# Order, slot assignment and hand-over schedule of the individually multiplied rows in the second FFN matmul, plus a small clean-up of the ordering state in `trunk`

A Trainium2 kernel in Tile, reviewed for correctness before it was run.

## The reference

~~~python
import math
import jax, jax.numpy as jnp
from jax import lax
import numpy as np
D_MODEL = 1024
BATCH = 1
SEQ = 512
DEPTH = 2
N_MIXERS = 4
RMS_EPS = 1e-6
LN_EPS = 1e-5
NEG_INF = -1e30
BIG = 1e9
D_FF = -(-8 * D_MODEL // (3 * 256)) * 256
CONV_WIDTH = 31
NSA_HEAD_DIM = 64
NSA_HEADS = D_MODEL // NSA_HEAD_DIM
NSA_KV_GROUPS = 4
NSA_CMP_BLOCK = 32
NSA_CMP_STRIDE = 16
NSA_SLC_BLOCK = 64
NSA_TOP_N = 16
NSA_LOCAL_BLOCKS = 2
NSA_WINDOW = 512
NSA_Q_CHUNK = 32
NSA_PROJ = NSA_HEADS * NSA_HEAD_DIM + 6 * NSA_KV_GROUPS * NSA_HEAD_DIM + 3 * NSA_HEADS
ROPE_THETA = 500000.0
ROPE_DIMS = NSA_HEAD_DIM // 4
S5_GROUP = 16
S5_STATE = 64
S5_N_GROUPS = D_MODEL // S5_GROUP
POOL_WINDOWS = (2, 4, 8, 16)
POOL_GROUP = D_MODEL // len(POOL_WINDOWS)
kernel_name = 'hybrid_conv_nsa_s5_pool_trunk'
def _n_layers_of(m):
    return (DEPTH - m + N_MIXERS - 1) // N_MIXERS
def rmsnorm(x, g):
    xf = x.astype(jnp.float32)
    y = xf * lax.rsqrt(jnp.mean(xf * xf, axis=-1, keepdims=True) + RMS_EPS)
    return (y * g.astype(jnp.float32)).astype(x.dtype)
def partial_rope(x, positions):
    half = ROPE_DIMS // 2
    inv_freq = ROPE_THETA ** (-jnp.arange(half, dtype=jnp.float32) / half)
    ang = positions.astype(jnp.float32)[:, None] * inv_freq[None, :]
    cos, sin = jnp.cos(ang), jnp.sin(ang)
    xr = x[..., :ROPE_DIMS].astype(jnp.float32)
    x1, x2 = xr[..., :half], xr[..., half:]
    rot = jnp.concatenate([x1 * cos - x2 * sin, x2 * cos + x1 * sin], axis=-1)
    return jnp.concatenate([rot.astype(x.dtype), x[..., ROPE_DIMS:]], axis=-1)
def masked_softmax(s, mask):
    s = jnp.where(mask, s.astype(jnp.float32), NEG_INF)
    return jax.nn.softmax(s, axis=-1) * mask.astype(jnp.float32)
def swiglu_ffn(h, w_in, w_out):
    gate, up = jnp.split(h @ w_in, 2, axis=-1)
    return (jax.nn.silu(gate) * up) @ w_out
def conformer_conv_module(h, w_in, b_in, w_dw, b_dw, ln_g, ln_b, w_out):
    a, g = jnp.split(h @ w_in + b_in, 2, axis=-1)
    u = a * jax.nn.sigmoid(g)
    u = lax.conv_general_dilated(
        u, w_dw[:, None, :].astype(u.dtype), window_strides=(1,),
        padding=[(CONV_WIDTH - 1, 0)], dimension_numbers=('NWC', 'WIO', 'NWC'),
        feature_group_count=D_MODEL) + b_dw
    uf = u.astype(jnp.float32)
    mu = jnp.mean(uf, axis=-1, keepdims=True)
    var = jnp.mean(jnp.square(uf - mu), axis=-1, keepdims=True)
    uf = (uf - mu) * lax.rsqrt(var + LN_EPS) * ln_g.astype(jnp.float32) + ln_b.astype(jnp.float32)
    u = jax.nn.silu(uf).astype(h.dtype)
    return u @ w_out
def nsa_attention(h, positions, w_in, q_gain, k_gain, cmp_pos, cmp_w1, cmp_b1, cmp_w2, w_out):
    bsz, seq, _ = h.shape
    H, G, dh = NSA_HEADS, NSA_KV_GROUPS, NSA_HEAD_DIM
    R = H // G
    qd, kvd = H * dh, 6 * G * dh
    proj = h @ w_in
    q = proj[..., :qd].reshape(bsz, seq, H, dh).transpose(0, 2, 1, 3)
    kv = proj[..., qd:qd + kvd].reshape(bsz, seq, 3, 2, G, dh).transpose(2, 3, 0, 4, 1, 5)
    gates = jax.nn.sigmoid(proj[..., qd + kvd:].astype(jnp.float32)).reshape(bsz, seq, 3, H)
    q = partial_rope(rmsnorm(q, q_gain), positions)
    k = partial_rope(rmsnorm(kv[:, 0], k_gain[:, None, None, None, :]), positions)
    v = kv[:, 1]
    n_cmp = (seq - NSA_CMP_BLOCK) // NSA_CMP_STRIDE + 1
    blk_idx = np.arange(n_cmp)[:, None] * NSA_CMP_STRIDE + np.arange(NSA_CMP_BLOCK)[None, :]
    kv_c = jnp.stack([k[0], v[0]])
    blocks = kv_c[:, :, :, blk_idx, :] + cmp_pos[:, None, None, None]
    flat = blocks.reshape(2, bsz, G, n_cmp, NSA_CMP_BLOCK * dh)
    hid = jax.nn.gelu(jnp.einsum('cbgnf,cfe->cbgne', flat, cmp_w1) + cmp_b1[:, None, None, None, :])
    comp = jnp.einsum('cbgne,cef->cbgnf', hid, cmp_w2)
    k_cmp, v_cmp = comp[0], comp[1]
    cmp_end = jnp.asarray(blk_idx[:, -1])
    n_sel = seq // NSA_SLC_BLOCK
    top_n = min(NSA_TOP_N, n_sel)
    c_start = np.arange(n_cmp) * NSA_CMP_STRIDE
    c_end = c_start + NSA_CMP_BLOCK - 1
    s_start = np.arange(n_sel) * NSA_SLC_BLOCK
    s_end = s_start + NSA_SLC_BLOCK - 1
    overlap = jnp.asarray(((c_start[:, None] <= s_end[None, :]) &
                           (c_end[:, None] >= s_start[None, :])).astype(np.float32))
    k_slc, v_slc = k[1], v[1]
    pad = ((0, 0), (0, 0), (NSA_WINDOW, 0), (0, 0))
    k_win, v_win = jnp.pad(k[2], pad), jnp.pad(v[2], pad)
    scale = dh ** -0.5
    sel_offsets = jnp.arange(NSA_SLC_BLOCK)
    blk_ids = jnp.arange(n_sel)
    gather = jax.vmap(jax.vmap(lambda arr, idx: arr[idx]))
    def chunk(c):
        q0 = c * NSA_Q_CHUNK
        t = q0 + jnp.arange(NSA_Q_CHUNK)
        qc = lax.dynamic_slice_in_dim(q, q0, NSA_Q_CHUNK, axis=2).reshape(bsz, G, R, NSA_Q_CHUNK, dh)
        s_c = jnp.einsum('bgrqd,bgnd->bgrqn', qc, k_cmp) * scale
        p_c = masked_softmax(s_c, cmp_end[None, :] <= t[:, None])
        o_c = jnp.einsum('bgrqn,bgnd->bgrqd', p_c, v_cmp)
        imp = jnp.einsum('bgrqn,ns->bgqs', p_c, overlap)
        cur = t // NSA_SLC_BLOCK
        valid = blk_ids[None, :] <= cur[:, None]
        forced = (blk_ids[None, :] == 0) | (blk_ids[None, :] >= cur[:, None] - (NSA_LOCAL_BLOCKS - 1))
        score = jnp.where(valid, jnp.where(forced, BIG, imp), -BIG)
        _, sel = lax.top_k(score, top_n)
        tok = (sel[..., None] * NSA_SLC_BLOCK + sel_offsets).reshape(bsz, G, -1)
        k_s = gather(k_slc, tok).reshape(bsz, G, NSA_Q_CHUNK, top_n * NSA_SLC_BLOCK, dh)
        v_s = gather(v_slc, tok).reshape(bsz, G, NSA_Q_CHUNK, top_n * NSA_SLC_BLOCK, dh)
        tok = tok.reshape(bsz, G, 1, NSA_Q_CHUNK, top_n * NSA_SLC_BLOCK)
        s_s = jnp.einsum('bgrqd,bgqkd->bgrqk', qc, k_s) * scale
        p_s = masked_softmax(s_s, tok <= t[:, None])
        o_s = jnp.einsum('bgrqk,bgqkd->bgrqd', p_s, v_s)
        kw = lax.dynamic_slice_in_dim(k_win, q0, NSA_Q_CHUNK + NSA_WINDOW, axis=2)
        vw = lax.dynamic_slice_in_dim(v_win, q0, NSA_Q_CHUNK + NSA_WINDOW, axis=2)
        kpos = q0 - NSA_WINDOW + jnp.arange(NSA_Q_CHUNK + NSA_WINDOW)
        rel = t[:, None] - kpos[None, :]
        mask_w = (rel >= 0) & (rel < NSA_WINDOW) & (kpos[None, :] >= 0)
        s_w = jnp.einsum('bgrqd,bgkd->bgrqk', qc, kw) * scale
        p_w = masked_softmax(s_w, mask_w)
        o_w = jnp.einsum('bgrqk,bgkd->bgrqd', p_w, vw)
        g = lax.dynamic_slice_in_dim(gates, q0, NSA_Q_CHUNK, axis=1)
        g = g.transpose(2, 0, 3, 1).reshape(3, bsz, G, R, NSA_Q_CHUNK, 1)
        return g[0] * o_c + g[1] * o_s + g[2] * o_w
    o = lax.map(chunk, jnp.arange(seq // NSA_Q_CHUNK))
    o = o.transpose(1, 0, 4, 2, 3, 5).reshape(bsz, seq, H * dh)
    return o.astype(h.dtype) @ w_out
def _linear_recurrence(e1, e2):
    a1, b1 = e1
    a2, b2 = e2
    return a1 * a2, a2 * b1 + b2
def s5_ssm(h, lam_re, lam_im, log_step, b_re, b_im, c_re, c_im, d_skip, w_glu, b_glu):
    bsz, seq, _ = h.shape
    f32 = jnp.float32
    lam = lax.complex(lam_re.astype(f32), lam_im.astype(f32))
    step = jnp.exp(log_step.astype(f32))[:, None]
    lam_bar = jnp.exp(lam * step)
    b_bar = ((lam_bar - 1.0) / lam)[:, :, None] * lax.complex(b_re.astype(f32), b_im.astype(f32))
    c_mat = lax.complex(c_re.astype(f32), c_im.astype(f32))
    def run_sequence(u):
        ug = u.astype(f32).reshape(seq, S5_N_GROUPS, S5_GROUP)
        bu = jnp.einsum('gpc,sgc->sgp', b_bar, ug)
        a = jnp.broadcast_to(lam_bar, bu.shape)
        _, states = lax.associative_scan(_linear_recurrence, (a, bu), axis=0)
        return jnp.einsum('gcp,sgp->sgc', c_mat, states).real.reshape(seq, D_MODEL)
    y = lax.map(run_sequence, h) + d_skip.astype(f32) * h.astype(f32)
    y = jax.nn.gelu(y).astype(h.dtype)
    a, g = jnp.split(y @ w_glu + b_glu, 2, axis=-1)
    return a * jax.nn.sigmoid(g)
def multiscale_pool(h, w_grp, scale):
    bsz, seq, _ = h.shape
    f32 = jnp.float32
    hf = h.astype(f32)
    csum = jnp.concatenate([jnp.zeros((bsz, 1, D_MODEL), f32), lax.cumsum(hf, axis=1)], axis=1)
    t = jnp.arange(seq)
    outs = []
    for gi, win in enumerate(POOL_WINDOWS):
        lo, hi = gi * POOL_GROUP, (gi + 1) * POOL_GROUP
        start = jnp.maximum(t + 1 - win, 0)
        cnt = (t + 1 - start).astype(f32)[None, :, None]
        pooled = (csum[:, 1:, lo:hi] - csum[:, start, lo:hi]) / cnt - hf[:, :, lo:hi]
        outs.append(jnp.einsum('bsc,cd->bsd', pooled, w_grp[gi].astype(f32)))
    return (jnp.concatenate(outs, axis=-1) * scale.astype(f32)).astype(h.dtype)
def setup_inputs(seed: int = 0) -> dict:
    key = jax.random.key(seed)
    keys = iter(jax.random.split(key, 64))
    f32 = jnp.float32
    def nrm(shape, s):
        return jax.random.normal(next(keys), shape, f32) * s
    nA, nB, nC, nD = [_n_layers_of(m) for m in range(N_MIXERS)]
    D, F = D_MODEL, D_FF
    H, G, dh, L = NSA_HEADS, NSA_KV_GROUPS, NSA_HEAD_DIM, NSA_CMP_BLOCK
    Gs, P, C = S5_N_GROUPS, S5_STATE, S5_GROUP
    inv2 = math.sqrt(0.5)
    return {
        'x': nrm((BATCH, SEQ, D), 1.0),
        'positions': jnp.arange(SEQ, dtype=jnp.int32),
        'norm_mix': 1.0 + nrm((DEPTH, D), 0.02),
        'norm_ffn': 1.0 + nrm((DEPTH, D), 0.02),
        'ffn_w_in': nrm((DEPTH, D, 2 * F), D ** -0.5),
        'ffn_w_out': nrm((DEPTH, F, D), F ** -0.5),
        'conv_w_in': nrm((nA, D, 2 * D), D ** -0.5),
        'conv_b_in': nrm((nA, 2 * D), 0.02),
        'conv_w_dw': nrm((nA, CONV_WIDTH, D), CONV_WIDTH ** -0.5),
        'conv_b_dw': nrm((nA, D), 0.02),
        'conv_ln_g': 1.0 + nrm((nA, D), 0.02),
        'conv_ln_b': nrm((nA, D), 0.02),
        'conv_w_out': nrm((nA, D, D), D ** -0.5),
        'nsa_w_in': nrm((nB, D, NSA_PROJ), D ** -0.5),
        'nsa_q_gain': 1.0 + nrm((nB, dh), 0.02),
        'nsa_k_gain': 1.0 + nrm((nB, 3, dh), 0.02),
        'nsa_cmp_pos': nrm((nB, 2, L, dh), 0.02),
        'nsa_cmp_w1': nrm((nB, 2, L * dh, dh), (L * dh) ** -0.5),
        'nsa_cmp_b1': nrm((nB, 2, dh), 0.02),
        'nsa_cmp_w2': nrm((nB, 2, dh, dh), dh ** -0.5),
        'nsa_w_out': nrm((nB, H * dh, D), (H * dh) ** -0.5),
        's5_lam_re': jnp.full((nC, Gs, P), -0.5, f32),
        's5_lam_im': jnp.broadcast_to(math.pi * jnp.arange(P, dtype=f32), (nC, Gs, P)),
        's5_log_step': jax.random.uniform(next(keys), (nC, Gs), f32, math.log(1e-3), math.log(1e-1)),
        's5_b_re': nrm((nC, Gs, P, C), inv2 * C ** -0.5),
        's5_b_im': nrm((nC, Gs, P, C), inv2 * C ** -0.5),
        's5_c_re': nrm((nC, Gs, C, P), inv2 * P ** -0.5),
        's5_c_im': nrm((nC, Gs, C, P), inv2 * P ** -0.5),
        's5_d': nrm((nC, D), 0.5),
        's5_w_glu': nrm((nC, D, 2 * D), D ** -0.5),
        's5_b_glu': nrm((nC, 2 * D), 0.02),
        'pool_w': nrm((nD, len(POOL_WINDOWS), POOL_GROUP, POOL_GROUP), POOL_GROUP ** -0.5),
        'pool_scale': 1.0 + nrm((nD, D), 0.05),
    }
def reference(x, positions, norm_mix, norm_ffn, ffn_w_in, ffn_w_out,
              conv_w_in, conv_b_in, conv_w_dw, conv_b_dw, conv_ln_g, conv_ln_b, conv_w_out,
              nsa_w_in, nsa_q_gain, nsa_k_gain, nsa_cmp_pos, nsa_cmp_w1, nsa_cmp_b1, nsa_cmp_w2, nsa_w_out,
              s5_lam_re, s5_lam_im, s5_log_step, s5_b_re, s5_b_im, s5_c_re, s5_c_im, s5_d, s5_w_glu, s5_b_glu,
              pool_w, pool_scale):
    for i in range(DEPTH):
        m, j = i % N_MIXERS, i // N_MIXERS
        h = rmsnorm(x, norm_mix[i])
        if m == 0:
            y = conformer_conv_module(h, conv_w_in[j], conv_b_in[j], conv_w_dw[j], conv_b_dw[j],
                                      conv_ln_g[j], conv_ln_b[j], conv_w_out[j])
        elif m == 1:
            y = nsa_attention(h, positions, nsa_w_in[j], nsa_q_gain[j], nsa_k_gain[j], nsa_cmp_pos[j],
                              nsa_cmp_w1[j], nsa_cmp_b1[j], nsa_cmp_w2[j], nsa_w_out[j])
        elif m == 2:
            y = s5_ssm(h, s5_lam_re[j], s5_lam_im[j], s5_log_step[j], s5_b_re[j], s5_b_im[j],
                       s5_c_re[j], s5_c_im[j], s5_d[j], s5_w_glu[j], s5_b_glu[j])
        else:
            y = multiscale_pool(h, pool_w[j], pool_scale[j])
        x = x + y.astype(x.dtype)
        h = rmsnorm(x, norm_ffn[i])
        x = x + swiglu_ffn(h, ffn_w_in[i], ffn_w_out[i]).astype(x.dtype)
    return x
_drawn_inputs = setup_inputs
def setup_inputs(seed=0):
    import zlib
    import numpy as np
    out = dict(_drawn_inputs(seed))
    spreads = {}
    factors = {'norm_mix': 3.831,
     'norm_ffn': 2.992,
     'conv_b_in': 4.181,
     'conv_ln_g': 3.724,
     'conv_ln_b': 4.288,
     'nsa_q_gain': 8.0,
     'nsa_k_gain': 8.0,
     'nsa_cmp_pos': 25.082,
     'nsa_cmp_b1': 24.722}
    for name, (base, spread) in spreads.items():
        noise = np.random.default_rng([zlib.crc32(name.encode()), seed]).standard_normal(out[name].shape)
        drawn = base * np.exp(spread * noise) if base else spread * noise
        out[name] = __import__('jax').numpy.asarray(drawn.astype(out[name].dtype))
    for name, factor in factors.items():
        out[name] = (out[name] * factor).astype(out[name].dtype)
    return out
~~~

## The kernel before

This version deadlocked:

~~~text
DeadlockException: Deadlock detected!
Tile r22_490_5317 (needed by I-5318, InstDMACopy from kernel.py::774) is waiting for a slot of tag 'r22' of pool 'sw' (bufs=2); all of that tag's slots are held by r22_432_4495, r22_449_4624.
Tile wr66_5177 (needed by I-5178, InstDMACopy from kernel.py::201) is waiting for a slot of tag 'wr' of pool 'wp' (bufs=3); all of that tag's slots are held by wr63_5047, wr64_5095, wr65_5138.
Tile posf_5108 (needed by I-5110, InstTensorCopy from kernel.py::124) is waiting for a slot of tag 'sq' of pool 'tp' (bufs=2); all of that tag's slots are held by pos_5069, y_453_4655.
If the tiles on a line above must be live at the same time, raise bufs= for their tag or give some of them another tag.
  line 1889, in kernel: with tile.TileContext(nc, schedule_with_timeline_sim=True) as tc:
~~~

Parts that the change does not touch are left out, as marked.

~~~python
import math
from contextlib import ExitStack
import numpy as np
import concourse.bass as bass
import concourse.tile as tile
from concourse import mybir
from concourse._compat import with_exitstack
F32 = mybir.dt.float32
F32R = mybir.dt.float32r
BF16 = mybir.dt.bfloat16
I32 = mybir.dt.int32
AF = mybir.ActivationFunctionType
ALU = mybir.AluOpType
AX = mybir.AxisListType
PSUM = bass.MemoryType.PSUM
P = 128
T = 512
D = 1024
NK = 8
FF = 2816
NF = 22
DH = 64
TAPS = 31
NCMP = 31
NEG = -1e30
RMS_EPS = 1e-6
LN_EPS = 1e-5
SCALE = DH ** -0.5
V_NM0, V_NF0, V_NM1, V_NF1 = 0, 8, 16, 24
V_BA, V_BG, V_BDW, V_LNG, V_LNB = 32, 40, 48, 56, 64
V_QG, V_KG, V_CB = 72, 73, 76
V_INVF, V_SGN, V_ISR, V_NISR = 78, 79, 80, 81
NVEC = 82
C_ID = 0
C_CADD = 128
C_CMUL = C_CADD + 256
NCST = C_CMUL + 128
N_MASK = 0
N_VM = 128
N_SEL = N_VM + 256
N_ST = N_SEL + 64
N_E = N_ST + 12
NNSA = N_E + 768
DVE_CONV = (0, 1)
PE_CONV = (2, 3, 4, 5, 6, 7)
LN_ORDER = (0, 1)
BAND_BUFS = 3
LOADED = 3
SPLIT = {7: 2}
EH = 2
TAPS_AT = {2: (2, 4), 3: (3, 5), 4: (3, 5), 5: (3, 5), 6: (7, 3, 3), 7: (4, 6, 3), 8: (4, 2)}
NLN = len(LN_ORDER)
PH_B = 48
NPH = PH_B + 8 * len(PE_CONV)
WARM0 = 10
WARMS = {"t": 8, "r": 9}
SUM_V = (0, 3)
QV_ORDER = (0, 1, 2, 3, 4, 5, 6, 7, 8, 9)
VW = (304, 256)
NSA_HOOKS = ("2", "3", "4", "5", "6", "7a", "b", "l")
LATE = {2: (2, 2), 3: (3, 3, 4), 4: (4, 5), 5: (5, 6), 6: (6, 7), 7: (7,)}
BESIDE = {
# ... lines 63 to 65 left out
    5: {"b": "r3 w i1 f0", 3: "s0123", 5: "y0 e0"},
    6: {"b": "r4 w f1", 4: "s45 ak", 5: "y1", 6: "e1", 7: "tk"},
    7: {"b": "ck w", 5: "bk r5"},
    8: {2: "n0 n1 mv w r6", 6: "N2 N3"},
    9: {"b": "x2 x3 d2 w r7", 4: "N4 N5 x4 x5"},
    10: {"b": "r8 w k2 d4", 2: "m0 h0", 4: "s6789 a0", 7: "t0"},
    11: {"b": "c0 w", 5: "b0 r9 i0"},
    12: {1: "q0 q1 w m0q r10", 5: "yc"},
    13: {1: "q2 q3 w r11 k4", 5: "p0", 6: "p1"},
}
V_BESIDE = (
    (("w r12", "st0", "p2m", "sABCD a1"), ("w sa", "t1", "r13 c1", ""), ("w", "", "", "")),
    (("ga", "w", "s0", "s1 b1"), ("", "s2 s3 w", "gb s4 l", "s5 st1"), ("s6 l", "s7 l", "sc cu", "")))
EVAC_V = ((1, 3), ())
V_BANK = (2, 3, 0, 1)
STK_P = (0,)
FILL = ("tr0 P1.0  P1.1 P1.2  P1.3 P1.4  n4 P1.5+d3  k3+P2.0 n5  P2.1+d5 P2.2  P2.3 P2.4  k5 P2.5  n6 n7+P3.0  "
        "P3.1 P3.2  P3.3 P3.4  wd P3.5  w0 -  w1").split()
SQB = 4
Q2B = 4
NREG = 4
NST = NF - NREG
NB = 7
EARLY = 3
SROWS = tuple(range(3, 11))
RROWS = tuple(f for f in range(NF) if f not in SROWS)
NR = len(RROWS)
NOUT = NK // 2
NALL = NST + NOUT
ROW_SLOT = {11: "gah", 12: "gal", 13: "S2", 14: "gbh", 15: "gbl", 16: "gah", 17: "gal", 18: "S2", 19: "gbh", 20: "gbl"}
ROW_AT = {1: (21, 11), 2: (12,), 3: (13,), 4: (14,), 5: (15,), 6: (16,), 7: (17,), 8: (18,), 9: (19,), 10: (20,)}
RAW_AT = {2: 0, 4: 1, 6: 2, 8: 3}
SUM_AT = {3: 0, 5: 1, 7: 2, 9: 3}
FINISHED = 2
TABLES_AT = {8: 0, 9: 1, 10: 2, 11: 3, 12: 4}
ROW_ORDER = {0: (0, 1, 2, 3, 4), NR - 1: (0, 1, 2, 7, 5, 6, 3, 4)}
OUT_N = 256
EDGE = 24
APART = 16
ASIDE = 32
BEFORE_SW = 24
SKEW = 4
def _two_pi_pieces():
    rest, out = 2.0 * math.pi, []
    for _ in range(4):
        e = math.floor(math.log2(rest))
        q = 2.0 ** (e - 4)
        piece = math.floor(rest / q) * q
        out.append(piece)
        rest -= piece
    out.append(float(np.float32(rest)))
    return out
class Ordered:
    def __init__(self, tc, eng, on):
        self.tc, self.eng, self.on = tc, eng, on
    def __getattr__(self, name):
# ... lines 122 to 131 left out
def trunk(ctx: ExitStack, tc: tile.TileContext, A, out):
    order = [False]
    nc = Engines(tc, order)
    cst = ctx.enter_context(tc.tile_pool(name="cst", bufs=1))
    ctx.enter_context(tc.tile_pool(name="edge", bufs=1, side="right")).tile([P, EDGE], F32, name="edge")
    xp = ctx.enter_context(tc.tile_pool(name="xp", bufs=1))
    wp = ctx.enter_context(tc.tile_pool(name="wp", bufs=3))
    tp = ctx.enter_context(tc.tile_pool(name="tp", bufs=2))
    hx = [ExitStack()]
    hps = [hx[0].enter_context(tc.tile_pool(name="hp", bufs=1, reuse_waits="tile"))]
# ... lines 142 to 158 left out
            add("fw_s", l * 4 + i, 1024)
        n = 2 * (NREG - 2) + NST
        for i in range(n):
            add("fw_in", l * n + i, 1024)
        for j in range(NR):
            add("fw_or", l * NR + j, 1024)
        for i in range(NOUT):
            add("fw_op", l * NOUT + i, 1024)
    add_ffn(0)
    for i in range(4):
        add("nw_s", i, 1024)
    for i in range(4):
        add("nw_k", i, 1024)
    for z in QV_ORDER:
        if z < 8:
            add("nw_q", z, 1024)
        else:
            w = VW[z - 8]
            add(f"nw_v{z - 8}a", 0, 3 * w)
            add(f"nw_v{z - 8}a", 1, 3 * w)
            add(f"nw_v{z - 8}b", 0, 2 * w)
    for i in range(8):
        add("nw_o", i, 1024)
    add_ffn(1)
    raws, split, los = {}, {}, set()
    pin, last = {}, {}
    def after(a, b):
        if b is not None:
            tc.add_manual_dep(a.ins, b.ins.name, mybir.DependencyInfo(
                mybir.DependencyClass.NoSync, mybir.DependencyReason.DATA), reason="order")
        return a
    state = {"next": 0, "end": 18}
    hold = [False]
    def held(ins):
        return tc.keep_in_program_order(ins) if hold[0] else ins
    def parted(ins):
        return ins if hold[0] == "pe" else held(ins)
    def w_dma(i):
        if i in raws or i >= len(units):
            return
        ap, cols = units[i]
        t = wp.tile([P, 1024], F32, tag="wr", name=f"wr{i}")
        nc.sync.dma_start(t[:, :cols], ap)
        raws[i] = t
    def w_hi(i):
        if i in split or i >= len(units):
            return
        w_dma(i)
        cols = units[i][1]
        hi = wp.tile([P, 1024], F32R, tag="wh", name=f"wh{i}", bufs=2)
        lo = wp.tile([P, 1024], F32R, tag="wl", name=f"wl{i}", bufs=2)
        parted(after(nc.scalar.activation(hi[:, :cols], raws[i][:, :cols], AF.Copy), pin.get(AF)))
        split[i] = (hi, lo)
    def w_lo(i=None):
        i = state["next"] if i is None else i
        if i in los or i not in split:
            return
        cols = units[i][1]
        hi, lo = split[i]
        parted(after(nc.vector.tensor_tensor(lo[:, :cols], raws[i][:, :cols], hi[:, :cols], ALU.subtract), pin.get(ALU)))
        los.add(i)
    def next_w(ahead=True):
# ... lines 221 to 229 left out
    zb = cst.tile([P, P], BF16, name="zb")
    nc.vector.memset(zb, 0.0)
    dummy = cst.tile([P, 8], F32, name="dummy")
    nc.scalar.activation(dummy[:, :1], zb[:, :1], AF.Copy)
    vec = cst.tile([P, NVEC], F32, name="vec")
    nc.sync.dma_start(vec, A["vec"])
    x = [xp.tile([P, T], F32, tag=f"x{m}", name=f"x{m}") for m in range(NK)]
# ... lines 237 to 241 left out
    cb = cx0.enter_context(tc.tile_pool(name="cb", bufs=1, side="right"))
    ph = cb.tile([P, NPH], F32, name="ph")
    wdw = cb.tile([P, NK * TAPS + EDGE + ASIDE], F32, name="wdw")[:, :NK * TAPS]
    wtab = cb.tile([P, len(PE_CONV) - LOADED, 320], F32, name="wtab")
    i16 = cb.tile([P, 16], F32, name="i16")
    cc = cst.tile([P, NCST], F32, name="cc")
# ... lines 248 to 253 left out
    ones1 = cst.tile([P, 1], F32, name="ones1")
    nc.gpsimd.memset(ones1, 1.0 / D)
    onesb = cst.tile([P, P], F32, name="onesb")
    nc.gpsimd.memset(onesb, 1.0 / D)
    halfpi = cst.tile([P, 1], F32, name="halfpi")
    nc.gpsimd.memset(halfpi, math.pi / 2)
    def mm3(ps, wh, wl, xh, xl, first, last):
        held(nc.tensor.matmul(ps, wh, xh, start=first, stop=False))
        held(nc.tensor.matmul(ps, wh, xl, start=False, stop=False))
        held(nc.tensor.matmul(ps, wl, xh, start=False, stop=last))
    def rsqrt(pool, a, rows, n, tag, eng=None):
        yt = pool.tile([rows, 2 * n], F32, tag=tag, name=nm("rsy"), bufs=1)
# ... lines 266 to 284 left out
    def split_x(m, gcol):
        hh[m] = hps[0].tile([P, T], F32R, tag=f"hh{m}", name=nm(f"hh{m}"))
        hl[m] = hps[0].tile([P, T], F32R, tag=f"hl{m}", name=nm(f"hl{m}"))
# ... lines 288 to 290 left out
    def sum_x(m, acc, eng=None, on_v=False):
        sq = acc if m == 0 else tp.tile([P, T], F32, tag="sq", name=nm("sq"))
# ... lines 293 to 303 left out
    def new_acc():
        return tp.tile([P, T], F32, tag="acc", name=nm("acc"), bufs=1)
    msq = [None]
    def norm_a(acc, pool, tag):
        ps = pool.tile([P, T], F32, tag=tag, name=nm("ssq"))
        for t in range(4):
            held(nc.tensor.matmul(ps[:, t:t + 1], acc[:, t * P:(t + 1) * P], ones1, start=True, stop=True))
        a = cst.tile([P, 4], F32, tag="ra", name=nm("ra"))
# ... lines 312 to 314 left out
    def norm_b(r, pool, tag):
        ps2 = pool.tile([P, T], F32, tag=tag, name=nm("rbc"))
# ... lines 317 to 319 left out
        R = tp.tile([P, T], F32, tag="Rb", name=nm("Rb"), bufs=1)
        nc.scalar.activation(R, ps2, AF.Copy)
        return R
    def proj_start(pool, tag, xh, xl, hooks=None, pre=None, into=None):
        hooks = hooks or {}
        pss = [] if into is None else into
        pss.extend(pool.tile([P, T], F32, tag=tag, name=nm("pp")) for _ in range(4))
        if pre:
            pre(0)
        for i in range(4):
            wh, wl = next_w()
            for k2 in range(2):
# ... lines 332 to 334 left out
                if k == 0 and pre:
                    for w, z in ((wh, xh), (wl, xh), (wh, xl)):
                        for m in range(4):
                            held(nc.tensor.matmul(pss[m], w[:, m * P:(m + 1) * P], z[0], start=w is wh and z is xh,
                                                  stop=False))
                for m in range(4 if k or not pre else 0):
                    c = slice(k2 * T + m * P, k2 * T + (m + 1) * P)
                    mm3(pss[m], wh[:, c], wl[:, c], xh[k], xl[k], k == 0, k == NK - 1)
# ... lines 343 to 349 left out
    def proj_tile(pool, tag, xh=None, xl=None, mid=None):
        xh, xl = xh or hh, xl or hl
        ps = pool.tile([P, T], F32, tag=tag, name=nm("pp"))
# ... lines 353 to 361 left out
    def conv_module():
        acc = new_acc()
        with ExitStack() as cx:
            cp = cx.enter_context(tc.tile_pool(name="cp", bufs=1, side="right"))
            ct = cx.enter_context(tc.tile_pool(name="ct", bufs=2, side="right"))
            pa = cx.enter_context(tc.tile_pool(name="pa", bufs=1, space=PSUM))
            px = ExitStack()
            pm = px.enter_context(tc.tile_pool(name="pm", bufs=4, space=PSUM))
            pc = px.enter_context(tc.tile_pool(name="pc", bufs=2, space=PSUM))
            warm(pc.tile([P, T], F32, tag="pc", name="warm"), WARM0)
            u = [cp.tile([P, 32 + T], F32, tag=f"u{i}", name=f"u{i}") for i in range(NK)]
# ... lines 373 to 377 left out
            def load_band(j):
                t = cp.tile([P, 320, 16], F32, tag="bd", bufs=BAND_BUFS, name=f"bd{j}")
# ... lines 380 to 382 left out
            def make_band(j):
                t = cp.tile([P, 320, 16], F32, tag="bd", bufs=BAND_BUFS, name=f"bd{j}")
# ... lines 385 to 389 left out
            pend = [pm.tile([P, T], F32, tag="pm", name=nm("pp")) for _ in range(2)]
# ... lines 391 to 403 left out
            for k in range(NK):
# ... lines 405 to 407 left out
                sq = acc if k == 0 else tp.tile([P, T], F32, tag="sq", name=nm("sq"))
# ... lines 409 to 416 left out
            gate = ct.tile([P, 1], F32, name="gate", bufs=1)
# ... lines 418 to 426 left out
            def glu_1(i, pA, pG):
                R = nrm["R"]
                gr = ct.tile([P, T], F32, tag="A", bufs=3, name=f"gr{i}")
                pe(nc.vector.tensor_tensor(gr, pG, R, ALU.mult))
                pe(nc.scalar.activation(gr, gr, AF.Sigmoid, bias=v(V_BG + i)))
                ar = ct.tile([P, T], F32, tag="B", bufs=1, name=f"ar{i}")
# ... lines 433 to 445 left out
            def tap_list():
                for i in DVE_CONV:
                    c = pc.tile([P, T], F32, tag="pc", name=f"cv{i}")
# ... lines 449 to 463 left out
            def conv_pe_load(i):
                f = cp.tile([P, 8, 68], F32, tag="uf", bufs=3, name=f"uf{i}")
# ... lines 466 to 470 left out
            def conv_mm(i, g0, n):
                ps = pm.tile([P, n, 64], F32, tag="pm", name=f"cpe{i}")
# ... lines 473 to 482 left out
            def conv_nb(i):
                j = PE_CONV.index(i)
                nb = cp.tile([P, 8, 64], F32, tag="c", bufs=2, name=f"nb{i}")
# ... lines 486 to 506 left out
            def ln_shift(i):
                ps = pa.tile([P, T], F32, tag="pa", name="shift")
                pe(nc.tensor.matmul(ps, onesb, vt[i], start=True, stop=True))
                s = ct.tile([P, T], F32, tag="s", name="s", bufs=1)
                pe(nc.scalar.activation(s, ps, AF.Copy, scale=float(D / 128)))
                s2 = cp.tile([P, 8, 64], F32, tag="c", bufs=2, name="s2")[:16]
# ... lines 513 to 515 left out
                sp = cp.tile([P, 64], F32, name="sp")
                nc.sync.dma_start(sp, z.rearrange("r c t -> (r c) t"))
                sh["s"], sh["sp"] = s, sp
            def ln_stat(i):
                pe(nc.vector.tensor_tensor(vch[i], vt[i], sh["s"], ALU.subtract))
                q = ct.tile([P, T], F32, tag="A", name=f"lsq{i}", bufs=3)
                pe(nc.scalar.activation(q, vch[i], AF.Square))
                return q
            def ln_sum(n, q):
                if n == 0:
                    sh["ps"] = pa.tile([P, T], F32, tag="pst", name="lnst", bufs=1)
                for e, z in enumerate((vch[LN_ORDER[n]], q)):
                    r0 = 64 * (n % 2) + 32 * e
                    pe(nc.tensor.matmul(sh["ps"][r0:r0 + 32], onesb[:, :32], z, start=n < 2, stop=n >= NLN - 2))
            def ph_sum(j):
                if j == 0:
                    sh["G"] = pm.tile([P, 8, 64], F32, tag="pm", name="lng")
                ce, q, n = sh["g", PE_CONV[j]]
                for g0 in range(0, 8, n):
                    gs = slice(g0, g0 + n)
                    for e, z in enumerate((ce, q)):
                        r0 = 64 * (j % 2) + 32 * e
                        pe(nc.tensor.matmul(sh["G"][r0:r0 + 32, gs], ph[:, :32], z[:, gs], start=j < 2,
                                            stop=j >= len(PE_CONV) - 2 and g0 + n == 8))
            def ln_tok():
                rows = ct.tile([P, 8, 64], F32, tag="ptap", name="rows", bufs=3)
                pe(nc.scalar.activation(rows, by_phase(sh["ps"]), AF.Copy))
                ps = pm.tile([P, 4, 2, 2, 32], F32, tag="pm", name="lnrt")
# ... lines 544 to 546 left out
                st = sh["st"] = ct.tile([P, 2, 4], F32, name="st4", bufs=1)
                nc.vector.tensor_reduce(st, ps[:, :, :, :, 0].rearrange("p t h e -> p e t h"), AX.X, ALU.add)
            def ln_rows():
                red = ct.tile([P, 64], F32, name="red", bufs=1)
                nc.vector.tensor_reduce(red, sh["G"].rearrange("p g t -> p t g"), AX.X, ALU.add)
                ps = pa.tile([P, 8], F32, tag="pst", name="lnpt", bufs=1)
# ... lines 553 to 558 left out
                var = ct.tile([P, 4], F32, name="var4", bufs=1)
# ... lines 560 to 563 left out
                mr = ct.tile([P, 4], F32, name="mr4", bufs=1)
                nc.vector.tensor_tensor(mr, mean, rs, ALU.mult)
                out_ = []
                for z, tag in ((rs, "pa"), (mr, "pst")):
                    pb = pa.tile([P, T], F32, tag=tag, name=nm("lnb"), bufs=1)
# ... lines 569 to 624 left out
            sh["w"] = pc.tile([P, T], F32, tag="pc", name="warm")
# ... lines 626 to 644 left out
            po = cx.enter_context(tc.tile_pool(name="po", bufs=6, space=PSUM, reuse_waits="tile"))
            ah, al = [], []
            lny = {}
            def ln_norm(i):
                if i in PE_CONV:
                    vch[i] = cp.tile([P, T], F32, tag="c", bufs=2, name=f"c{i}")
# ... lines 651 to 654 left out
                lny[i] = ct.tile([P, T], F32, tag="A", bufs=3, name=f"lny{i}")
                if i == 0:
                    box["a"] = [cp.tile([P, NK, T], F32R, tag="bd", bufs=BAND_BUFS, name=f"a{s}") for s in range(2)]
# ... lines 658 to 682 left out
    def ffn(acc, gnext, layer, between=None):
        gcol = (V_NF0, V_NF1)[layer]
        H = T // 2
        def pe(ins):
            return ins if order[0] else tc.keep_in_program_order(ins)
        with ExitStack() as cx:
            fp = cx.enter_context(tc.tile_pool(name="fp", bufs=1, side="right", reuse_waits="tile"))
            ft = cx.enter_context(tc.tile_pool(name="ft", bufs=1, side="right", reuse_waits="tile"))
            pm = cx.enter_context(tc.tile_pool(name="fpm", bufs=6, space=PSUM, reuse_waits="tile"))
            pa = cx.enter_context(tc.tile_pool(name="fpa", bufs=2, space=PSUM, reuse_waits="tile"))
            sx = ExitStack()
            sx.enter_context(tc.tile_pool(name="aside", bufs=1, side="right")).tile([P, ASIDE], F32, name=nm("aside"))
            sb = sx.enter_context(tc.tile_pool(name="sb", bufs=1, side="right", reuse_waits="tile"))
            sx.enter_context(tc.tile_pool(name="apart", bufs=1, side="right")).tile([P, BEFORE_SW], F32, name=nm("apart"))
            sw = sx.enter_context(tc.tile_pool(name="sw", bufs=1, side="right", reuse_waits="tile"))
# ... lines 698 to 704 left out
            def split_last(part):
                m, g = NK - 1, v(gcol + NK - 1)
                if part == 0:
                    hh[m] = hps[0].tile([P, T], F32R, tag=f"hh{m}", name=nm(f"hh{m}"))
                    hl[m] = hps[0].tile([P, T], F32R, tag=f"hl{m}", name=nm(f"hl{m}"))
# ... lines 710 to 713 left out
            def divide(f, pool):
                ah[f] = pool.tile([P, T], F32R, tag=f"ah{f}", name=nm("ah"))
                al[f] = pool.tile([P, T], F32R, tag=f"al{f}", name=nm("al"))
                held(nc.scalar.activation(ah[f], ys[f], AF.Copy))
                held(nc.vector.tensor_tensor(al[f], ys[f], ah[f], ALU.subtract))
            def new_y(f):
                k = f - EARLY - 1
                if f < EARLY or k >= 2 * NK:
                    ys[f] = tp.tile([P, T], F32, tag="sq", name=nm("y"))
                elif k < 0:
                    ys[f] = fp.tile([P, T], F32, tag=f"y{f}", name=nm("y"))
                else:
                    ys[f] = hps[0].tile([P, T], F32, tag=f"h{'hl'[k // NK]}{k % NK}", name=nm("y"))
                return ys[f]
            gs = {}
            def act_g(f, pG):
                g = gs[f] = ft.tile([P, T], F32, tag="g", name=nm("g"))
# ... lines 731 to 737 left out
            ball = sb.tile([P, 8 * NB * H + 2 * SKEW], F32R, name=nm("ball"))
            def operand_z(c):
                z, zt = (sw.tile([P, 2 * T], F32, tag="gagb"[c % 2 * 2:][:2] + e, name=nm("z")) for e in "hl")
# ... lines 741 to 765 left out
            def operand_tl(c):
                nc.vector.tensor_tensor(bl[c][:, 3 * H:], ops[c][1], bh[c][:, 3 * H:], ALU.subtract)
            S, S2, raw, part = {}, {}, {}, {}
            def fw_x(n):
                return A["fw_x"][layer * NALL + n]
            def s_load(n):
                if n < NALL:
                    raw[n] = sw.tile([P, T], F32, tag="r22", bufs=2, name=nm("r22"))
                    nc.sync.dma_start(raw[n], fw_x(n)[:, :T])
            def s_pre(n):
                if n < NALL:
                    S[n] = sw.tile([P, 2 * T], F32, tag="S", bufs=3, name=nm("S"))
# ... lines 778 to 782 left out
            def s_add(n):
                if n < NALL:
                    w = raws[u0 + n + (NR if n >= NST else 0)]
                    t = S2[n] = sw.tile([P, 2 * T], F32, tag="S2", name=nm("S2"))
                    pe(nc.gpsimd.tensor_tensor(t[:, :T], S[n][:, :T], w[:, :T], ALU.add))
                    pe(nc.gpsimd.tensor_tensor(t[:, T:], t[:, :T], w[:, T:2 * T], ALU.add))
            def s_part(n, key, *of):
                h_ = sw.tile([P, len(of) * T], F32R, tag=key + "h", name=nm("sh"))
                l_ = sw.tile([P, len(of) * T], F32R, tag=key + "l", name=nm("sl"))
                for i, z in enumerate(of):
                    c = slice(i * T, (i + 1) * T)
                    pe(nc.scalar.activation(h_[:, c], z, AF.Copy))
                    pe(nc.vector.tensor_tensor(l_[:, c], z, h_[:, c], ALU.subtract))
                part[n, key] = (h_, l_)
            def s_g1(n):
                if n < NALL:
                    s_part(n, "ga", S[n][:, :T], S2[n][:, :T])
            def s_g2(n):
                s_part(n, "gb", S[n][:, T:], S2[n][:, T:])
            def product(ps, w, i, b, first, last):
                wh, wl = w
                for c in range(4):
                    k = slice(i * T + c * P, i * T + (c + 1) * P)
                    t = slice(b * H, (b + 1) * H)
                    for q, (p_, m_) in enumerate(((wh, bh), (wh, bl), (wl, bh))):
                        pe(nc.tensor.matmul(ps[:, :H], p_[:, k], m_[c][:, t], start=first and c == 0 and q == 0,
                                            stop=last and c == 3 and q == 2, skip_group_check=True))
            def copied(ps, tag):
                t = ft.tile([P, H], F32, tag=tag, name=nm(tag))
                pe(nc.scalar.activation(t, ps[:, :H], AF.Copy))
                return t
            def bank():
                return pm.tile([P, T], F32, tag="pm", name=nm("st"))
# ... lines 816 to 822 left out
            def finish(q):
                pe(nc.scalar.activation(q["g"], q["g"], AF.Silu))
                q["t"] = ft.tile([P, H], F32, tag="t22", name=nm("t22"))
                pe(nc.vector.tensor_tensor(q["t"], q["a"][:, :H], q["c5"], ALU.subtract))
            def pair(n, prev):
                q = dict(n=n, a=bank())
                last = n == NST - 1
                w1 = next_w(False)
                product(q["a"], w1, 0, 0, True, True)
# ... lines 832 to 835 left out
                s_pre(n + 3)
                if not last:
                    s_add(n + 1)
                s_load(n + 2)
# ... lines 840 to 852 left out
                c2 = copied(q["a"], "c2")
                if not last:
                    s_g1(n + 1)
                else:
                    product(q["a"], part[n, "gb"], 0, 4, False, True)
                product(q["d"], part[n, "gb"], 1, 2, False, True)
                g = q["g"] = ft.tile([P, T], F32, tag="g", name=nm("g"))
                pe(nc.vector.tensor_tensor(g[:, :H], b[:, :H], c1, ALU.subtract))
                if not last:
                    product(q["a"], part[n, "gb"], 0, 4, False, True)
                pe(nc.vector.tensor_tensor(g[:, H:], q["d"][:, :H], c2, ALU.subtract))
# ... lines 864 to 874 left out
            def reg_tile(hooks):
                wh, wl = next_w()
                ps = pm.tile([P, T], F32, tag="pm", name=nm("pp"))
# ... lines 878 to 907 left out
            hps[0] = hx[0].enter_context(tc.tile_pool(name="hp", bufs=1, reuse_waits="tile"))
# ... lines 909 to 914 left out
            def row_part(f):
                if f in ROW_SLOT:
                    t = sw.tile([P, 2 * T], F32R, tag=ROW_SLOT[f], name=nm("row"))
                    rh[f] = h_, l_ = t[:, :T], t[:, T:]
                else:
                    rh[f] = h_, l_ = [sw.tile([P, T], F32R, tag="gc" + e, name=nm("row")) for e in "hl"]
# ... lines 921 to 930 left out
            def raw_blocks(c):
                y1, y2 = ys[SROWS[c]], ys[SROWS[c + 4]]
                block(c, slice(0, H), y1[:, :H], True)
                block(c, slice(H, 3 * H), y2)
# ... lines 935 to 939 left out
            def sum_blocks(c):
                block(c, slice(3 * H, 5 * H), ys[SROWS[c]])
                block(c, slice(5 * H, 7 * H), ys[SROWS[c + 4]])
            def row_mm(j, ms):
                wh, wl = rw[j]
                for m in ms:
                    if m not in pss:
                        pss[m] = pa.tile([P, T], F32, tag="pa", name=nm("st")) if m in (3, 4) else bank()
                    c = slice(m * P, (m + 1) * P)
                    mm3(pss[m], wh[:, c], wl[:, c], *rh[RROWS[j]], j == 0, j == NR - 1)
            def start(j):
                rw[j] = next_w(False)
# ... lines 952 to 965 left out
            for j in range(1, NR):
                start(j)
                for f in ROW_AT.get(j, ()):
                    row_part(f)
                if j in RAW_AT:
# ... lines 971 to 984 left out
            for m in ROW_ORDER[NR - 1]:
                pe(nc.vector.tensor_tensor(x[m], x[m], pss[m], ALU.add))
            acc = new_acc() if gnext is not None else None
            def add_half(m, h, ps):
                z = x[m][:, h * H:(h + 1) * H]
# ... lines 990 to 997 left out
            def give(m):
                if gnext is not None:
                    hold[0], order[0] = False, True
                    finish_x(m, gnext, acc, nc.gpsimd)
# ... lines 1002 to 1064 left out
    def rope_tables():
        rp = hx[0].enter_context(tc.tile_pool(name="rp", bufs=1))
        cosT = rp.tile([P, T], F32, name="cosT")
        sinT = rp.tile([P, T], F32, name="sinT")
        g = nc.vector
        z = {}
        def load():
            z["pos"] = tp.tile([P, T], I32, tag="sq", name="pos")
            nc.gpsimd.dma_start(z["pos"], A["positions"].partition_broadcast(P))
        def turns():
            pf = z["pf"] = tp.tile([P, T], F32, tag="sq", name="posf")
            n = z["n"] = tp.tile([P, T], F32, tag="sq", name="ropen")
# ... lines 1077 to 1096 left out
    def nsa(acc, cosT, sinT, gnext):
        cx = ExitStack()
        def pool(cxx, name, bufs, **kw):
            return cxx.enter_context(tc.tile_pool(name=name, bufs=bufs, **kw))
        ap_ = pool(cx, "ap", 1, side="right", reuse_waits="tile")
        mask = ap_.tile([P, T], F32, name="mask")
# ... lines 1103 to 1105 left out
        def consts(p):
            z = qk.tile([P, T], F32, tag="q2", name="cn", bufs=Q2B)
            nc.sync.dma_start(z[:, :256], A["cn"][:, N_VM:N_VM + 256])
            ez = [qk.tile([64, T], F32, tag=t, name=nm("cne"), bufs=b) for t, b in (("q2", Q2B), ("sc", 1))]
            for i in range(2):
                nc.sync.dma_start(ez[i][:, :384], A["cn"][:64, N_E + 384 * i:N_E + 384 * i + 384])
            sel = p.tile([P, 76], F32, name="sel")
            nc.sync.dma_start(sel, A["cn"][:, N_SEL:N_E])
            nc.sync.dma_start(mask[:, 384:], A["cn"][:, N_MASK:N_MASK + 128])
            er = [ap_.tile([P, 4, P], F32R, name="er"), p.tile([P, 2, P], F32R, name="ek")]
# ... lines 1116 to 1122 left out
            for i in range(2):
                r_ = p.tile([P, T], F32, name=nm("rot"))
# ... lines 1125 to 1127 left out
        def qk_sum(C, ps):
            a = C["p"].tile([P, T], F32, tag="qsq", name=nm("qa"), bufs=SQB)
            nc.scalar.activation(a, ps, AF.Copy)
            return a
        def qk_rs(C, a, n):
            p = C["p"]
            pt = p2.tile([P, 4, n], F32, tag="p2", name=nm("qat"))
            for t in range(4):
                (nc.tensor.matmul(pt[:, t, :], a[:, t * P:(t + 1) * P], C["sel"][:, 64:64 + n], start=True, stop=True))
            y2 = p.tile([P, 4, 2, 32], F32, tag="qy2", name=nm("qy2"))
            nc.gpsimd.memset(y2, 0.0)
            def chain():
                b = p.tile([P, 4 * n], F32, tag="qb", name=nm("qb"))
# ... lines 1141 to 1148 left out
        def qk_bc(C, y2, scale=1.0):
            py = p2.tile([P, T], F32, tag="p2", name=nm("qyt"))
            for t in range(4):
                (nc.tensor.transpose(py[:64, t * P:(t + 1) * P], y2[:, t].rearrange("p a n -> p (a n)"), ident))
            ys = ap_.tile([P, T], F32R, tag="qys", name=nm("qys"), bufs=1)
# ... lines 1154 to 1157 left out
        def qk_bcast(c, y):
            bc = p2.tile([P, T], F32, tag="p2", name=nm("bc"))
# ... lines 1160 to 1170 left out
        def load_w1(c):
            t = ap_.tile([P, 2, 8, DH], F32, tag="w1v", name=f"w1_{c}", bufs=2)
            nc.sync.dma_start(t, A["cw1"][c])
            w1[c] = t
        kr = [qk.tile([P, 16, 2, 32], F32, tag="S", name=f"kr{c}", bufs=3) for c in range(2)]
        kb = {}
        C = consts(kp)
        w2 = kp.tile([P, 2, DH], F32, name="w2")
# ... lines 1179 to 1190 left out
        def gain(e, ps):
            q = ap_.tile([P, T], F32, tag=f"kst{e}", name=nm("kraw")) if e < 6 else \
                op.tile([P, T], F32, tag=f"o{e - 6}", name=nm("qraw"))
# ... lines 1194 to 1200 left out
        def square(e, ps):
            sqs[e] = kp.tile([P, T], F32, tag="qsq", name=nm("qsq"), bufs=SQB)
# ... lines 1203 to 1206 left out
        def nsa_hooks():
# ... lines 1208 to 1214 left out
            hs = {}
            for i, z in enumerate(NSA_HOOKS):
                fs = [f[q] for q in z]
                hs[i] = lambda fs=fs: [g() for g in fs]
# ... lines 1219 to 1229 left out
        def cmp_move(c):
            kb[c] = qk.tile([P, 8, 2, 66], F32, tag="S", name=f"kb{c}", bufs=3)
# ... lines 1232 to 1248 left out
        def rope_1(e):
            t1s[e] = kp.tile([P, T], F32, tag="t1", name=nm("t1"), bufs=1)
# ... lines 1251 to 1262 left out
        def k_move(c):
            k2s = []
            for par in range(2):
                hs = slice(par * 64, par * 64 + 64)
                k2 = qk.tile([P, T], F32, tag="q2", name=nm("k2"), bufs=Q2B)
# ... lines 1268 to 1271 left out
        def k_stack(c):
            br, a = divmod(c, 2)
            for par in range(2):
                k2 = box["k2", c][par]
                tag = f"kst{c}" if par else f"ks{br}{a}"
                t = ap_.tile([P, T], F32R, tag=tag, name=nm("kst"))
                kl = ap_.tile([P, T], F32R, name=f"kl{br}{a}{par}")
# ... lines 1279 to 1281 left out
        def cmp_mlp(c):
            z = p2.tile([P, 65], F32, tag="p2", name=nm("z"))
# ... lines 1284 to 1288 left out
            hid = kp.tile([P, 2, 32], F32, name=f"hid{c}")
            nc.gpsimd.memset(hid, 0.0)
            box["hid", c] = hid, z
        def cmp_hid_a(c):
            hid, z = box["hid", c]
            cb = kp.tile([P, 1], F32, name=f"cb{c}")
# ... lines 1295 to 1297 left out
            t = kp.tile([P, 2, 31], F32, name=f"gt{c}")
# ... lines 1299 to 1307 left out
        def cmp_k():
            hid = box["hid", 0][0]
            for a in range(2):
                pk = p2.tile([P, DH], F32, tag="p2", name=nm("pk"))
# ... lines 1312 to 1314 left out
                kc = ap_.tile([P, 64], F32, name=f"kcb{a}")
# ... lines 1316 to 1320 left out
        def cmp_v1(a):
            h4 = box["h4", a] = kp.tile([P, 4, 32], F32, tag="h4", name=nm("h4"))
            nc.vector.tensor_copy(h4, box["hid", 1][0][:, a:a + 1, :].to_broadcast([P, 4, 32]))
        def cmp_v2(a):
            pks = box["pk", a] = [p2.tile([P, DH], F32, tag="p2", name=nm("pk")) for _ in range(2)]
# ... lines 1326 to 1329 left out
        def cmp_v3(a):
            pks = box["pk", a]
            for jj in range(2):
                vm = kp.tile([P, P], F32, tag="vm", name=nm("vm"))
# ... lines 1334 to 1336 left out
                vch_ = ap_.tile([P, P], F32R, name=f"vch{a}{jj}")
                vcl_ = ap_.tile([P, P], F32R, name=f"vcl{a}{jj}")
# ... lines 1339 to 1344 left out
        def q_pair(p):
            a = p // 2
            sc = qk.tile([P, 4, 2, 64], F32, tag="sc", name=nm("sc"), bufs=1)
            def move(jj):
                q = oT[2 * p + jj]
                box["q2", jj] = []
                for par in range(2):
                    hs = slice(par * 64, par * 64 + 64)
                    q2 = qk.tile([P, T], F32, tag="q2", name=nm("q2"), bufs=Q2B)
# ... lines 1354 to 1356 left out
            def stacks(jj):
                j = 2 * p + jj
                S2 = qk.tile([P, 1088], F32R, tag="S", name=nm("St"), bufs=3)
                for par in range(2):
                    ls = slice(64 - par * 64, 128 - par * 64)
                    q2 = box["q2", jj][par]
                    S = S2[:, par * T:par * T + T]
# ... lines 1364 to 1370 left out
            def scores(jj):
                q = oT[2 * p + jj]
                ps = p2.tile([P, 4, 64], F32, tag="p2", name=nm("psc"))
# ... lines 1374 to 1378 left out
            def soft_a():
                s3 = sc.rearrange("p t j (h n) -> p (t j h) n", h=2)
                m = qk.tile([P, 16 + APART], F32, tag="cm", name=nm("cm"), bufs=1)[:, :16]
# ... lines 1382 to 1385 left out
            def soft_c():
                s3 = sc.rearrange("p t j (h n) -> p (t j h) n", h=2)
                l = qk.tile([P, 16], F32, tag="cl", name=nm("cl"), bufs=1)
# ... lines 1389 to 1396 left out
            def trans():
                pt = p2.tile([P, T], F32, tag="p2", name=nm("pct"))
                for t in range(4):
                    pe(nc.tensor.transpose(pt[:, t * P:(t + 1) * P], sc[:, t].rearrange("p j n -> p (j n)"), ident))
                ph = q3[1].tile([P, T], F32R, tag="pch", name=nm("pch"))
                pl = q3[1].tile([P, T], F32R, tag="pcl", name=nm("pcl"))
# ... lines 1403 to 1413 left out
        def sums(name, cs, n):
            if ("sq", name) not in box:
                box["sq", name] = p2.tile([P, T], F32, tag="O", name=nm("psq"), bufs=1)
# ... lines 1417 to 1445 left out
        extra["sABCD"] = lambda: sums(1, range(10, 14), 4)
        for i, (g, n, scale) in enumerate((("k", 12, 1.0), (0, 8, -SCALE), (1, 8, -SCALE))):
            extra[f"a{g}"] = lambda g=g: box.update({("qa", g): qk_sum(C, box["sq", g])})
            extra[f"t{g}"] = lambda g=g, n=n: box.update({("qc", g): qk_rs(C, box["qa", g], n)})
# ... lines 1450 to 1471 left out
        for e in range(2, 14):
# ... lines 1473 to 1482 left out
            ps = px.tile([P, T], F32, tag="px", name=nm("pp"))
# ... lines 1484 to 1497 left out
        gates = ap_.tile([P, 4, 48], F32, name="gates")
        def v_mm(wn, pst, k0, n, w, hooks):
            wh, wl = wn
            both = w > 256
            for t in range(4):
                run(hooks[t])
                for k in range(k0, k0 + n):
# ... lines 1505 to 1507 left out
                    sp = k == NK - 1 and (both or t % 2 == 1)
                    for o, (l, r) in enumerate(((hh, wh), (hh, wl), (hl, wh))):
                        nc.tensor.matmul(pst[t], l[k][:, tk], r[:, c], start=st and o == 0, stop=sp and o == 2,
                                         skip_group_check=not both)
        def v_evac(hf, pst):
            br = 1 + hf
            z = vf[br] = ap_.tile([P, 4, 256], F32, tag="w1v", name=f"v{br}", bufs=2)
# ... lines 1515 to 1523 left out
        def v_half(hf, pst, *hooks):
            w = VW[hf]
            for i, (k0, n) in enumerate(((0, 3), (3, 3), (6, 2))):
                wn = next_w(False)
                if hf == 0 or i < 2:
# ... lines 1529 to 1543 left out
        pst = [px.tile([P, VW[0]], F32, tag="px", name=nm("pv")) for _ in range(4)]
# ... lines 1545 to 1558 left out
        def begin(j, par, br):
            U = dict(j=j, par=par, br=br)
            U["P"] = q3[(2 * j + br - 1) % 2].tile([P, 1280], F32, tag="Pm", name=nm("Pm"), bufs=2)
            U["mx"] = qk.tile([P, 4], F32, tag="mx", name=nm("mx"), bufs=4)
            U["sm"] = qk.tile([P, 4], F32, tag="sm", name=nm("sm"), bufs=4)
# ... lines 1564 to 1566 left out
        def score(U, t):
# ... lines 1568 to 1575 left out
            ps = pS[len(pS) > 1 and n_s[0] % 3 == 2].tile([P, T], F32, tag="S", name=nm("S"))
# ... lines 1577 to 1597 left out
        def flip(parts, tag, eng):
            pt = p2.tile([P, T], F32, tag="p2", name=nm("T"))
            t_ = box["q4"].tile([P, T], F32, tag=tag, name=nm("t"), bufs=2 if tag != "t2" else 1)
# ... lines 1601 to 1613 left out
        def values(Us):
            j, br = Us[0]["j"], Us[0]["br"]
            a = j // 4
            if br == 1:
                ob[j] = (p2, pO)[j % 2].tile([P, T], F32, tag="O", name=nm("O"), bufs=1)
# ... lines 1619 to 1624 left out
            for kc in (2, 3, 1, 0):
                last = br == 2 and kc == 0
                for par in range(2):
                    g = slice((2 * a + par) * DH, (2 * a + par + 1) * DH)
                    pe(nc.tensor.matmul(o[par * 64:par * 64 + 64, P * kc:], vf[br][:, kc, g], Us[par][kc], start=False,
                                        stop=last))
                if last:
                    outs.append((j, o))
        def out_parts():
            if outs:
                j, o = outs.pop()
                h_ = op.tile([P, T], F32R, tag=f"o{j}", name=nm("oh"))
                l_ = oha.tile([P, T], F32R, name=nm("ol"))
# ... lines 1638 to 1642 left out
        N = len(us)
        fill_ = list(FILL)
        U = {}
# ... lines 1646 to 1667 left out
        start(0)
        for i, (par, t) in enumerate((par, t) for par in range(2) for t in (3, 2, 1, 0)):
            extra[f"s{i}"] = lambda par=par, t=t: box.update(S=score(U[0][par], t))
        box["steps"] = True
        pvs = [pv.tile([P, T], F32, name=nm("pv")) for _ in range(2)]
# ... lines 1673 to 1678 left out
        pool(ox, "aside", 1, side="right").tile([P, APART], F32, name="aside")
# ... lines 1680 to 1682 left out
        for n in range(1, N + 2):
            S = n < N
            F = n <= N
# ... lines 1686 to 1722 left out
        with ExitStack() as cxo:
            po = pool(cxo, "apo", 8, space=PSUM, **rw)
            acc = new_acc()
            for m in range(NK):
                ps = proj_tile(po, "po", oh, ol)
                pin.clear()
                order[0] = m == NK - 1
                nc.vector.tensor_tensor(x[m], x[m], ps, ALU.add)
# ... lines 1731 to 1743 left out
    def tables(i):
        if not rope:
            rope.extend(rope_tables())
        rope[2][i]()
# ... lines 1748 to 1752 left out
def _constants():
# ... lines 1754 to 1766 left out
    for t in range(4):
        tok = t * P + p
        ok = (16 * n[None, :] + 31 <= tok[:, None]) & (n[None, :] < NCMP)
        c[:, C_CADD + 64 * t:C_CADD + 64 * t + 64] = np.tile(np.where(ok, 0.0, NEG), (1, 2))
# ... lines 1771 to 1781 left out
    return c, z, np.tile(np.eye(16, dtype=np.float32), (8, 1)), ph
# ... lines 1783 to 1785 left out
def _layout(a):
# ... lines 1787 to 1814 left out
    for n, i in enumerate(PE_CONV):
        o["ph"][:, PH_B + 8 * n:PH_B + 8 * n + 8] = np.tile(bdw[i], (8, 1))
# ... lines 1817 to 1819 left out
    c16 = np.arange(16)
    for n, i in enumerate(PE_CONV):
        w = wdw[:, i * P:(i + 1) * P].reshape(TAPS, 16, 8)
        for ph in range(8):
# ... lines 1824 to 1846 left out
    for l in range(2):
# ... lines 1848 to 1852 left out
        fi.append(np.concatenate([t[:r], gate]))
        w = f["ffn_w_out"][l].reshape(NF, P, D)
        rows.append(w[list(RROWS)])
        t = w[list(SROWS)].reshape(8, P, NK, P).transpose(2, 1, 0, 3).reshape(NK, P, 1024)
        prs.append(t[0::2])
        gate, up = np.concatenate([gate, t[0::2]]), np.concatenate([up, t[1::2]])
# ... lines 1859 to 1880 left out
def kernel(**inputs):
# ... lines 1882 to 1885 left out
    aps = {k: nc.dram_tensor(k, a.shape, mybir.dt.from_np(a.dtype), kind="ExternalInput").ap()
           for k, a in arrays.items()}
    out = nc.dram_tensor("outT", (NK, P, T), F32, kind="ExternalOutput").ap()
# ... lines 1889 to 1894 left out
~~~

## The change

The second FFN product takes fourteen row blocks one at a time. This version moves row 20 from near the end of that sequence to directly after row 11, so that its activation tile in the shared `sq` tag is given up early. The rope tables, built during the later rows, then find both `sq` slots free. `ROW_SLOT` and `ROW_AT` are now derived from `RROWS` so that slot rotation and preparation lead follow the new order, and an unused dictionary is dropped.

~~~diff
--- before.py
+++ after.py
@@ -87,14 +87,14 @@
 NST = NF - NREG
 NB = 7
 EARLY = 3
 SROWS = tuple(range(3, 11))
-RROWS = tuple(f for f in range(NF) if f not in SROWS)
+RROWS = (0, 1, 2, 11, 20, 12, 13, 14, 15, 16, 17, 18, 19, 21)
 NR = len(RROWS)
 NOUT = NK // 2
 NALL = NST + NOUT
-ROW_SLOT = {11: "gah", 12: "gal", 13: "S2", 14: "gbh", 15: "gbl", 16: "gah", 17: "gal", 18: "S2", 19: "gbh", 20: "gbl"}
-ROW_AT = {1: (21, 11), 2: (12,), 3: (13,), 4: (14,), 5: (15,), 6: (16,), 7: (17,), 8: (18,), 9: (19,), 10: (20,)}
+ROW_SLOT = {f: ("gah", "gal", "S2", "gbh", "gbl")[i % 5] for i, f in enumerate(RROWS[3:13])}
+ROW_AT = {1: (21, 11), **{j: (RROWS[j + 2],) for j in range(2, 11)}}
 RAW_AT = {2: 0, 4: 1, 6: 2, 8: 3}
 SUM_AT = {3: 0, 5: 1, 7: 2, 9: 3}
 FINISHED = 2
 TABLES_AT = {8: 0, 9: 1, 10: 2, 11: 3, 12: 4}
@@ -180,9 +180,9 @@
     for i in range(8):
         add("nw_o", i, 1024)
     add_ffn(1)
     raws, split, los = {}, {}, set()
-    pin, last = {}, {}
+    pin = {}
     def after(a, b):
         if b is not None:
             tc.add_manual_dep(a.ins, b.ins.name, mybir.DependencyInfo(
                 mybir.DependencyClass.NoSync, mybir.DependencyReason.DATA), reason="order")
~~~

## The check

The check is the build for the chip, then a run in the instruction-level simulator with its race detector on. The run must end, and the outputs must be finite and agree with the reference within bounds. The ways it can end:

A. it passes
B. a data race: two accesses to the same memory (SBUF, PSUM or DRAM) that nothing orders, a PSUM bank conflict among them
C. a semaphore race: a wait that different increments can meet, or an increment or clear that is not ordered with a wait and can change what the wait sees
D. deadlock or hang: instructions wait on each other for ever, whether the build finds the cycle, the simulator stops, or the run times out
E. NaN or inf turns up in an output or on the way
F. wrong values: finite, but they differ from the reference by more than the check allows
G. a read of memory that was never written or still holds another tile's data, or an access out of bounds
H. the build refuses the kernel: no space, an operand or instruction that the hardware rules do not allow, or a check of the builder such as low-precision accumulation
I. the chip stops the program with an error

## The review, before the run

**The old cycle.** `new_y` puts `f >= 20` in `tp` tag `sq`, which has two buffers, so `y20` and `y21` fill the tag when the rows begin. In the old order `row_part(21)` ran at j=1 and `row_part(20)` only at j=10. `TABLES_AT = {8: 0, 9: 1, ...}` writes `pos` at j=8, into the slot that `y21` left. At j=9 `posf` needs the other slot, which `y20` still held. Vector work is kept in program order, so the subtraction that frees `y20` stood behind the copy that waited for it. The message agrees, naming `pos_5069` and `y_453_4655` as holders. The `r22` and `wr` lines read as consequences of the stalled engines.

**The new order.** `RROWS[4]` is 20, and `ROW_AT` gives `{j: (RROWS[j + 2],)}`, so row 20 is prepared at j=2. `y21` is released at j=1 and `y20` at j=2, both well before j=8. `pos` takes one slot and `posf` the other. `ropen` takes the slot of `pos` once the first copy has read it. The tile numbers support this: `posf_5108` is first used by I-5110, a TensorCopy. The next users of `sq` are the squares in `sum_x`, reached through `give` after the rows, when the tables are done.

**Is `y20` ready at j=2?** The name counter puts `y_453` four names after `r22_449`, inside the last pair. `y20` therefore exists before the rows start, and before `y21`, which is already consumed at j=1.

**Row slots.** `RROWS[3:13]` is 11, 20, 12..19, and `i % 5` rotates `gah`, `gal`, `S2`, `gbh`, `gbl`. Position p is prepared at j=p-2. From position 8 on, the previous row in its tag, at position p-5, was multiplied at j=p-5, three steps earlier. Each tag sees the same positions as before; only the row number differs. Row 21 is not in `ROW_SLOT` and keeps the `gc` tiles. After the rows, `S2` and the `ga`/`gb` tags are reused at the same steps as before.

**Preparation before use.** Rows 0, 1 and 2 stay first. Position 3 is prepared at j=1, position 12 (row 19) at j=10, and row 21 at j=1 for its product at j=13. `ROW_AT` prepares each of the eleven rows once.

**The `hp` tiles.** Rows 12 to 19 are released one step later than before, the last at j=10. The visible new `hp` tiles come from `split_x` through `give`, after j=13, so nothing visible waits for them earlier.

**Weights and values.** The host packs `w[list(RROWS)]`, and `row_mm` multiplies by `rh[RROWS[j]]`, so both sides permute together. Start stays at `j == 0` and stop at `j == NR - 1`, on the same PSUM tiles. Only the fp32 summation order changes. `SROWS` and its blocks are untouched, and together the two tuples still cover 0..21 exactly once.

**Space and dtypes.** No tile changes shape, pool or dtype, and each tag sees the same positions as before, so space use and operand legality are unchanged.

**Removed `last`.** The visible uses are parameters or locals (`mm3`, `product`, `pair`, `values`). A use of the dictionary in an omitted line would raise a NameError at build, which is unlikely for a deliberate clean-up.

**Least trusted place.** Everything scheduled after j=9 of layer 0 deserves the least trust: the rest of the tables, the output pairs, NSA and layer 1. The previous build stopped before it could prove these free of cycles. Within that, the `sq` rotation through `pos`, `posf` and `ropen` has no spare slot. If an omitted Vector line read `pos` again after `ropen` was written, it would deadlock. `ropen` being F32, with no second integer tile visible, suggests that `pos` is not read again.

Chances: A 0.75, B 0.01, C 0.01, D 0.13, E 0.01, F 0.03, G 0.02, H 0.03, I 0.01.

Forecast: A

## The result

The version passed the check. It also gave the right result on a Trainium2 chip.

## Why

**The cycle in the failed build.** `new_y` gives `f >= 20` a tile of tag `sq` (`k >= 2 * NK`, with `k = f - EARLY - 1`). Pool `tp` has two buffers, and the rope tables use the same tag for `pos`, `posf` and `ropen`.

In code order, `y20` and `y21` are written first. `pos` follows, then `posf`. The old `ROW_AT` put `row_part(20)` last, at j=10, while `TABLES_AT = {8: 0, 9: 1, ...}` starts the tables at j=8. If table steps 0 and 1 are `load` and `turns`, `posf` is first written at j=9, one trip before the old row 20 was prepared.

The waiter, `posf`, therefore stood before the work that would free the holder's slot. The tool message agrees: `posf_5108` waits, and the holders are `pos_5069` and `y_453_4655`. With the engines stalled there, the `r22` and `wr` waits look like consequences. The change leaves both tags alone and the build now completes, which supports that reading.

**What closes it.** `RROWS[4]` is now 20, and `ROW_AT` contains `{j: (RROWS[j + 2],) for j in range(2, 11)}`. Row 20 is prepared at j=2 and row 21 at j=1, so both `sq` slots are released by work ahead of j=8. `pos` and `posf` can take one each, and `ropen` can follow `pos`. Moving row 20 anywhere that is prepared after j=9 would put the old order back. The failed build is the case with it at j=10.

**Slots of the split rows.** `ROW_SLOT` takes `i % 5` over `RROWS[3:13]`. Position p is prepared at j=p-2, and from position 8 on the previous row in its tag, position p-5, is multiplied at j=p-5. For `gah`, row 11 is read at j=3 and row 15, position 8, is written at j=6. The positions per tag are those of the old table, so only the row numbers moved.

**Preparation before use.** Row 20 is made at j=2 and read at j=4. Row 19 is made at j=10 and read at j=12. Changing `RROWS` while keeping the old `ROW_AT` would have made `row_mm` ask for `rh[20]` at j=4, before `row_part(20)` at j=10. That variant was not run.

**Weights against activations.** The host packs `w[list(RROWS)]` and the kernel multiplies by `rh[RROWS[j]]`. One tuple drives both. A host list left ascending would give finite wrong sums; not run. `j == 0` and `j == NR - 1` still bound each accumulation, so only the fp32 order of addition differs, and the check accepted it.

**Tiles held longer.** Rows 12 to 19 leave their `hp` tiles one trip later, the last at j=10. The visible new users, in `split_x`, come after the final rows.

**The removed `last`.** Its visible uses are parameters or locals, and the build raised no missing name.

**Not settled.** `y_453` fits row 20, but its number is not tied to a row by the visible lines. The last lines of `row_part` and the table step list are left out. No run separates the reordering from the removal of `last`, though the latter touches no tile.

## On a chip

The result states that the version also gave the right result on a Trainium2 chip, so the simulator's pass is confirmed for that run; the number of chip runs is not shown. A simulator pass alone leaves timing open.

## The review in hindsight

The review was right. The deciding step was to set the trip that frees each `sq` tile against the trip that needs one: "`y21` is released at j=1 and `y20` at j=2, both well before j=8." It also checked that slot rotation, preparation lead and host packing all follow `RROWS`.

One step claims more than it shows. From `y_453` standing four names after `r22_449` it concludes that `y20` exists "before `y21`". Nearness of two names does not say which row the tile carries, nor the order of the two rows. The forecast needed `y20` to be ready by j=2, not to precede `y21`, and the passing run bears that readiness out. Its reserve about later code that the previous build never proved free of cycles was fair, and the run has now answered it.

## What to carry to other kernels

When two phases share a tag, list in code order the first write of each new tile and the last read of each old one; a waiter placed before the work that frees its holder can deadlock the build. Moving that freeing work earlier can cure this without more buffers, as the passing run shows. When a sequence is reordered, check that slot tables, preparation lead and host packing follow the same tuple, and recompute the distance between reuses.
